# A change to a kernel

A Trainium2 kernel in Tile for eight cores. Each change is traced through the code before it is run; then its result is given, and at the end why.

## The inputs

From the reference program:

~~~python
D_MODEL = 1024
BATCH = 1
SEQ = 2048
DEPTH = 2
CHUNK = 64
Q_BLOCK = 128
CONV_K = 4
EPS = 1e-6
GLA_HEADS = 4
GLA_DK = 64
GLA_DV = 128
GLA_QK = GLA_HEADS * GLA_DK
GLA_WIDTH = GLA_HEADS * GLA_DV
GLA_GATE_RANK = 16
GLA_GATE_TEMP = 16.0
DIFF_HEADS = 4
DIFF_DH = 64
DIFF_DV = 2 * DIFF_DH
DIFF_QK = DIFF_HEADS * 2 * DIFF_DH
DIFF_WIDTH = DIFF_HEADS * DIFF_DV
MIX_WIDTH = GLA_WIDTH + DIFF_WIDTH
GLA_CONV_WIDTH = 2 * GLA_QK + GLA_WIDTH
SPLIT_SIZES = (GLA_QK, GLA_QK, GLA_WIDTH, GLA_GATE_RANK, GLA_WIDTH,
               DIFF_QK, DIFF_QK, DIFF_WIDTH, DIFF_WIDTH)
IN_WIDTH = 2 * GLA_QK + 2 * GLA_WIDTH + GLA_GATE_RANK + 2 * DIFF_QK + 2 * DIFF_WIDTH
kernel_name = "hybrid_gla_diffattn_adaln_trunk"
_drawn_inputs = setup_float32
def setup_float32(seed: int = 0) -> dict:
    key = jax.random.key(0)
    ks = jax.random.split(key, 18)
    f32 = jnp.float32
    L, D = DEPTH, D_MODEL
    n = lambda k, s, sc: (jax.random.normal(k, s, f32) * sc)
    return {
        "x": n(ks[0], (BATCH, SEQ, D), 1.0),
        "c": n(ks[1], (BATCH, D), 1.0),
        "w_ada": n(ks[2], (L, D, 3 * D), 0.5 * D ** -0.5),
        "b_ada": n(ks[3], (L, 3 * D), 0.02),
        "norm_g": 1.0 + n(ks[4], (L, D), 0.02),
        "w_in": n(ks[5], (L, D, IN_WIDTH), D ** -0.5),
        "conv_w": n(ks[6], (L, CONV_K, GLA_CONV_WIDTH), CONV_K ** -0.5),
        "w_gk": n(ks[7], (L, GLA_GATE_RANK, GLA_QK), GLA_GATE_RANK ** -0.5),
        "b_gk": n(ks[8], (L, GLA_QK), 0.1),
        "gla_norm_g": 1.0 + n(ks[9], (L, GLA_DV), 0.02),
        "qn_g": 1.0 + n(ks[10], (L, DIFF_DH), 0.02),
        "kn_g": 1.0 + n(ks[11], (L, DIFF_DH), 0.02),
        "lam_q1": n(ks[12], (L, DIFF_DH), 0.1),
        "lam_k1": n(ks[13], (L, DIFF_DH), 0.1),
        "lam_q2": n(ks[14], (L, DIFF_DH), 0.1),
        "lam_k2": n(ks[15], (L, DIFF_DH), 0.1),
        "diff_norm_g": 1.0 + n(ks[16], (L, DIFF_DV), 0.02),
        "w_out": n(ks[17], (L, MIX_WIDTH, D), MIX_WIDTH ** -0.5),
    }
def setup_float32(seed=0):
    import zlib
    import numpy as np
    out = dict(_drawn_inputs(seed))
    spreads = {}
    factors = {'b_ada': 2.755,
     'norm_g': 8.0,
     'w_gk': 3.956,
     'b_gk': 8.0,
     'gla_norm_g': 8.0,
     'qn_g': 8.0,
     'kn_g': 8.0,
     'lam_q1': 8.0,
     'lam_k1': 8.0,
     'lam_q2': 8.0,
     'lam_k2': 8.0,
     'diff_norm_g': 8.0}
    for name, (base, spread) in spreads.items():
        noise = np.random.default_rng([zlib.crc32(name.encode()), seed]).standard_normal(out[name].shape)
        drawn = base * np.exp(spread * noise) if base else spread * noise
        out[name] = __import__('jax').numpy.asarray(drawn.astype(out[name].dtype))
    for name, factor in factors.items():
        out[name] = (out[name] * factor).astype(out[name].dtype)
    return out
def setup_inputs():
    return {k: jnp.asarray(v).astype(jnp.bfloat16) for k, v in setup_float32(0).items()}
~~~

## The kernel

This version passes the check below.

~~~python
import math
import numpy as np
import concourse.bass as bass
from concourse import mybir
F32, BF16, F16 = mybir.dt.float32, mybir.dt.bfloat16, mybir.dt.float16
AF = mybir.ActivationFunctionType
OP = mybir.AluOpType
AX = mybir.AxisListType
EPS = 1e-6
GROUPS = [list(range(8))]
def input_shard_spec():
    eight = ("core_a", "core_b", "hbm")
    return {
        "x": (None, eight, None),
        "w_ada": (None, None, eight),
        "b_ada": (None, eight),
    }
def _tables():
    ident = np.eye(128, dtype=np.float32)
    t = np.arange(128)
    same = (t[:, None] // 64) == (t[None, :] // 64)
    suf = (same & (t[:, None] > t[None, :])).astype(np.float32)
    chunk = np.zeros((128, 2), np.float32)
    chunk[:64, 0] = 1
    chunk[64:, 1] = 1
    common = np.concatenate([ident, suf, chunk], axis=1)
    per = np.zeros((8, 128, 256 + 8), np.float32)
    for r in range(8):
        s = r % 2
        for half in range(2):
            last = 64 * (2 * s + half + 1)
            per[r, half, last:256] = -1e30
            per[r, 64 + half, last:256] = -1e30
        per[r, :, 256 + 0:256 + r] = 1.0
    ind = np.zeros((128, 128), np.float32)
    for b in (0, 64):
        ind[b, :64] = 1
        ind[b + 1, 64:] = 1
    return common, per, ind
def kernel(tc, ins, outs):
    nc = tc.nc
    V, A, P, T = nc.vector, nc.scalar, nc.gpsimd, nc.tensor
    common_np, per_np, ind_np = _tables()
    common_d = nc.inline_tensor(common_np, name="common_tab")
    per_d = nc.inline_tensor(per_np, name="percore_tab")
    ind_d = nc.inline_tensor(ind_np, name="ind_tab")
    from contextlib import ExitStack
    with ExitStack() as es:
        pool = lambda n, b, **k: es.enter_context(tc.sbuf_pool(name=n, bufs=b, **k))
        cst = pool("cst", 1)
        wp = pool("wp", 1)
        lay = pool("lay", 1)
        wk = pool("wk", 2)
        sm = pool("sm", 4)
        psS = es.enter_context(tc.psum_pool(name="psS", bufs=2))
        psM = es.enter_context(tc.psum_pool(name="psM", bufs=3))
        psO = es.enter_context(tc.psum_pool(name="psO", bufs=1))
        A.preload_act_table_set("exp_and_others")
        es.enter_context(tc.manual_schedule(engines={mybir.EngineType.PE}))
        pid_sp = nc.sync.partition_id()
        pid_v = nc.vector.partition_id()
        def bcast(ap1d, n):
            return ap1d.unsqueeze(0).broadcast_to([128, n])
        T128 = lambda n: slice(n * 128, (n + 1) * 128)
        rows = cst.tile([30, 128], BF16, name="rows")
        crow = cst.tile([64, 128], BF16, name="crow")
        xb = lay.tile([128, 2, 1024], BF16, name="xb", tag="mix")
        wada = [lay.tile([128, 8, 384], BF16, name="wada0", tag="wada"), None]
        common = cst.tile([128, 258], F32, name="common")
        percore = cst.tile([128, 264], F32, name="percore")
        indf = cst.tile([128, 128], F32, name="indf")
        nc.sync.dma_start(out=rows[0:8], in_=ins["c"][0].rearrange("(k p) -> k p", p=128))
        nc.scalar.dma_start(out=xb[:, 0], in_=ins["x"][0][0:128, :])
        nc.sync.dma_start(out=rows[8:14], in_=ins["b_ada"].rearrange("l (j p) -> (l j) p", p=128))
        nc.scalar.dma_start(out=xb[:, 1], in_=ins["x"][0][128:256, :])
        nc.sync.dma_start(out=rows[14:30], in_=ins["norm_g"].rearrange("l (k p) -> (l k) p", p=128))
        nc.sync.dma_start(out=common[:], in_=common_d[:, :])
        nc.sync.dma_start(out=wada[0][:], in_=ins["w_ada"][0].rearrange("(k p) c -> p k c", p=128))
        nc.sync.dma_start(out=crow[:], in_=ins["conv_w"].rearrange("l j (t p) -> (l j t) p", p=128))
        CH = [(2064, 512), (1552, 512), (2576, 512), (0, 512), (512, 512), (1024, 16), (1040, 512), (3088, 512)]
        DK, DQ, DV, GQK, GV, GLR, GZ, DZ = range(8)
        def load_win(l, tiles, cis):
            for ci in cis:
                o, n = CH[ci]
                t = wp.tile([128, 8, n], BF16, name=f"win{ci}", tag=f"win{ci}")
                nc.sync.dma_start(out=t[:], in_=ins["w_in"][l].rearrange("(k p) c -> p k c", p=128)[:, :, o:o + n])
                tiles[ci] = t
            return tiles
        def load_wout(l):
            t = wp.tile([128, 8, 1024], BF16, name="wout", tag="wout")
            nc.sync.dma_start(out=t[:], in_=ins["w_out"][l].rearrange("(k p) c -> p k c", p=128))
            return t
        gts = {}
        def flat_bcast(n, w):
            t = cst.tile([128, 2, w], BF16, name=n + "_b")
            nc.sync.dma_start(out=t[:].rearrange("p l d -> p (l d)"), in_=ins[n][:, :].rearrange("l d -> (l d)").unsqueeze(0).broadcast_to([128, 2 * w]))
            gts[n] = t
        win = load_win(0, {}, [DK])
        for n in ("kn_g", "qn_g"):
            flat_bcast(n, 64)
        load_win(0, win, [DQ, DV])
        nc.sync.dma_start(out=percore[:], in_=per_d[bass.ds(pid_sp, 1), :, :].rearrange("o p f -> p (o f)"))
        nc.sync.dma_start(out=indf[:], in_=ind_d[:, :])
        load_win(0, win, [GQK, GLR])
        gkwA = cst.tile([17, 2, 256], BF16, name="gkwA")
        nc.sync.dma_start(out=gkwA[0:16], in_=ins["w_gk"].rearrange("l r c -> r l c"))
        nc.sync.dma_start(out=gkwA[16:17], in_=ins["b_gk"][:, :].unsqueeze(0))
        for n in ("lam_q1", "lam_k1", "lam_q2", "lam_k2"):
            flat_bcast(n, 64)
        load_win(0, win, [GV])
        flat_bcast("gla_norm_g", 128)
        flat_bcast("diff_norm_g", 128)
        load_win(0, win, [GZ, DZ])
        ident = common[:, 0:128]
        identb = cst.tile([128, 128], BF16, name="identb")
        V.tensor_copy(identb[:], ident)
        ident16 = cst.tile([128, 128], F16, name="ident16")
        V.tensor_copy(ident16[:], ident)
        suf16 = cst.tile([128, 130], F16, name="suf16")
        V.tensor_copy(suf16[:], common[:, 128:258])
        negh = cst.tile([128, 16], F32, name="negh")
        V.memset(negh[:], -0.5)
        def psm(dt=F32):
            return psM.tile([128, 512], dt, name="mm", tag="mm")
        def psb():
            return psS.tile([128, 1024], F32, name="S")
        po_all = psO.tile([128, 4, 128], F32, name="O")
        def rsqrt(out, in_, scale, bias):
            n = in_.shape[1]
            P.tensor_scalar(out, in_, scale, bias, op0=OP.mult, op1=OP.add)
            P.tensor_tensor(out, out, negh[:, 0:n], op=OP.pow)
        pr = psm(BF16)
        T.transpose(pr[:, 0:30], rows[:], identb[0:30, 0:30])
        prm = cst.tile([128, 30], F32, name="prm")
        V.tensor_copy(prm[:], pr[:, 0:30])
        badaT = prm[:, 8:14].rearrange("p (l j) -> p l j", l=2)
        ngT = prm[:, 14:30].rearrange("p (l k) -> p l k", l=2)
        ct = cst.tile([128, 8], F32, name="ct")
        A.activation(ct[:], prm[:, 0:8], AF.Tanh, scale=0.5)
        V.tensor_scalar(ct[:], ct[:], 0.5, 0.5, op0=OP.mult, op1=OP.add)
        cact = cst.tile([128, 8], F16, name="cact")
        V.tensor_tensor(cact[:], ct[:], prm[:, 0:8], op=OP.mult)
        mods = {}
        def do_mod(l):
            ps = psm()
            for j in range(3):
                for k in range(8):
                    T.matmul(ps[:, j:j + 1], lhsT=wada[l][:, k, T128(j)], rhs=cact[:, k:k + 1], start=(k == 0), stop=(k == 7))
            m = cst.tile([128, 3], F32, name=f"modm{l}")
            V.tensor_tensor(m[:], ps[:, 0:3], badaT[:, l, :], op=OP.add)
            every = cst.tile([128, 8, 3], F32, name=f"mode{l}")
            with tc.collective(replica_groups=GROUPS, shared_outs=[every[:]], sems=1, stream="mod") as cc:
                (recv,) = cc.sems
                cc.remote_dma_broadcast_einops(every[:], m[:], remote_sem=recv, repeat="R p f -> S p R f")
                cc.wait_inc(recv, 16, acquire=[every[:]])
            mods[l] = [every[:].rearrange("p r j -> p (r j)"), None]
        def mod_g1(l):
            mf = mods[l][0]
            g1 = cst.tile([128, 8], F32, name=f"g1_{l}")
            V.scalar_tensor_tensor(g1[:], mf[:, 8:16], 1.0, ngT[:, l, :], op0=OP.add, op1=OP.mult)
            mods[l][1] = g1
        xf = lay.tile([128, 2, 1024], F32, name="xf")
        def norm_x(src, a, halves=1):
            ss = sm.tile([128, 2], F32, name="ss")
            junk = wk.tile([128, 1024], F32, name="junk", tag="nS")
            w = 1024 // halves
            for h in range(halves):
                A.activation(junk[:, h * w:(h + 1) * w], src[:, a, h * w:(h + 1) * w], AF.Square, accum_out=ss[:, h:h + 1])
            rs = sm.tile([128, 1], F32, name="rs")
            if halves == 2:
                P.tensor_tensor(ss[:, 0:1], ss[:, 0:1], ss[:, 1:2], op=OP.add)
            rsqrt(rs[:], ss[:, 0:1], 1.0 / 1024, EPS)
            xn = wk.tile([128, 1024], F32, name="xn", tag=f"P{a}")
            V.tensor_scalar(xn[:], src[:, a, :], rs[:], None, op0=OP.mult)
            return xn
        def xn_T(xn):
            ps = psb()
            for k in range(8):
                T.transpose(ps[:, T128(k)], xn[:, T128(k)], ident)
            return ps
        def hT_evac(hT, a, ps, mf, g1):
            for k in range(8):
                if k % 8 in (1, 4, 6):
                    A.activation(hT[:, k, T128(a)], ps[:, T128(k)], AF.Identity, scale=g1[:, k:k + 1], bias=mf[:, k:k + 1])
                else:
                    V.tensor_scalar(hT[:, k, T128(a)], ps[:, T128(k)], g1[:, k:k + 1], mf[:, k:k + 1], op0=OP.mult, op1=OP.add)
        def new_hT():
            return lay.tile([128, 8, 256], F16, name="hT", tag="hT")
        maskb = cst.tile([128, 256], BF16, name="maskb")
        ind = cst.tile([128, 128], BF16, name="ind")
        cw = cst.tile([128, 64], F32, name="cw")
        msk = percore[:, 256:264]
        do_mod(0)
        xns = [norm_x(xb, a) for a in range(2)]
        xps = [xn_T(xns[a]) for a in range(2)]
        pr2 = psm(BF16)
        T.transpose(pr2[:, 0:64], crow[:], identb[0:64, 0:64])
        V.tensor_copy(cw[:], pr2[:, 0:64])
        mod_g1(0)
        hT = new_hT()
        for a in range(2):
            hT_evac(hT, a, xps[a], *mods[0])
        for l in range(2):
            mf, g1 = mods[l]
            if l == 0:
                wada[1] = lay.tile([128, 8, 384], BF16, name="wada1", tag="wada")
                nc.sync.dma_start(out=wada[1][:], in_=ins["w_ada"][1].rearrange("(k p) c -> p k c", p=128))
            wo = load_wout(l)
            lam_init = 0.8 - 0.6 * math.exp(-0.3 * l)
            kg = lay.tile([128, 64], F32, name="kg", tag="kg")
            V.scalar_tensor_tensor(kg[:], gts["qn_g"][:, l, :], 0.125, gts["kn_g"][:, l, :], op0=OP.mult, op1=OP.mult)
            mine = lay.tile([128, 8, 640], F16, name="mine", tag="mine")
            qn = lay.tile([128, 2, 512], F16, name="qn", tag="qn")
            kn = lay.tile([128, 2, 512], F16, name="kn", tag="kn")
            mv = mine[:].rearrange("p (h s) f -> p h s f", s=2)
            def proj(ci, a, out):
                for k in range(8):
                    T.matmul(out, lhsT=hT[:, k, T128(a)], rhs=win[ci][:, k, :], start=(k == 0), stop=(k == 7))
            def qknorm(ci, a, ps):
                sq = wk.tile([128, 512], F32, name="sq", tag="t2k", bufs=3)
                A.activation(sq[:], ps, AF.Square)
                ss = sm.tile([128, 8], F32, name="ss8")
                V.tensor_reduce(ss[:], sq[:].rearrange("p (g d) -> p g d", d=64), axis=AX.X, op=OP.add)
                rs = sm.tile([128, 8], F32, name="rs8")
                rsqrt(rs[:], ss[:], 1.0 / 64, EPS)
                pv = ps.rearrange("p (g d) -> p g d", d=64)
                rb = rs[:].unsqueeze(2).broadcast_to([128, 8, 64])
                if ci == DQ:
                    V.tensor_tensor(qn[:, a, :].rearrange("p (g d) -> p g d", d=64), pv, rb, op=OP.mult)
                else:
                    kt = wk.tile([128, 8, 64], F32, name="kt", tag="t2k", bufs=3)
                    V.tensor_tensor(kt[:], pv, rb, op=OP.mult)
                    V.tensor_tensor(kn[:, a, :].rearrange("p (g d) -> p g d", d=64), kt[:],
                                    kg[:].unsqueeze(1).broadcast_to([128, 8, 64]), op=OP.mult)
            def qk_T(ci, a):
                src = kn if ci == DK else qn
                ps = psm(F16)
                for h in range(4):
                    T.transpose(ps[:, T128(h)], src[:, a, T128(h)], ident16[:])
                pv = ps[:].rearrange("p (h f) -> p h f", h=4)
                if ci == DK:
                    A.copy(mv[:, :, 0, T128(a)], pv)
                    V.tensor_copy(mv[:, :, 1, T128(a)], pv)
                else:
                    V.tensor_copy(mv[:, :, a, 256:384], pv)
            def v_proj(a):
                ps = psm()
                proj(DV, a, ps[:])
                pv = ps[:].rearrange("p (h f) -> p h f", h=4)
                A.copy(mv[:, :, 0, 384 + a * 128:512 + a * 128], pv)
                V.tensor_copy(mv[:, :, 1, 384 + a * 128:512 + a * 128], pv)
            uT = lay.tile([128, 8, 259], F16, name="uT", tag="uT")
            def u_proj(c2):
                ps = psm()
                for cc_ in range(2):
                    ct = c2 * 2 + cc_
                    wt = win[GQK] if ct < 4 else win[GV]
                    for k in range(8):
                        T.matmul(ps[:, cc_ * 256:(cc_ + 1) * 256], lhsT=wt[:, k, T128(ct % 4)], rhs=hT[:, k, :], start=(k == 0), stop=(k == 7))
                A.copy(uT[:, c2 * 2:c2 * 2 + 2, 3:259], ps[:].rearrange("p (c t) -> p c t", c=2))
            psK = psb()
            for a in range(2):
                proj(DK, a, psK[:, a * 512:(a + 1) * 512])
                qknorm(DK, a, psK[:, a * 512:(a + 1) * 512])
            psQ = psb()
            for a in range(2):
                proj(DQ, a, psQ[:, a * 512:(a + 1) * 512])
                qknorm(DQ, a, psQ[:, a * 512:(a + 1) * 512])
            v_proj(0)
            qk_T(DK, 0)
            v_proj(1)
            qk_T(DK, 1)
            u_proj(0)
            qk_T(DQ, 0)
            u_proj(1)
            qk_T(DQ, 1)
            E = lay.tile([128, 8, 640], F16, name="E", tag="E")
            with tc.collective(replica_groups=GROUPS, shared_outs=[E[:]], sems=1, stream="qkv") as cc:
                (recv,) = cc.sems
                cc.remote_dma_broadcast_einops(E[:], mine[:], remote_sem=recv, rearrange="R p S f -> S p R f")
                cc.wait_inc(recv, 16, acquire=[E[:]])
            u_proj(2)
            u_proj(3)
            halo_s = lay.tile([128, 8, 3], F16, name="halo_s", tag="halo_s")
            V.tensor_copy(halo_s[:], uT[:, :, 256:259])
            halo = lay.tile([128, 9, 24], F16, name="halo", tag="halo")
            V.memset(halo[:, 0, :], 0.0)
            with tc.collective(replica_groups=GROUPS, shared_outs=[halo[:, 1:9, :]], sems=1, stream="halo") as cc:
                (recv,) = cc.sems
                cc.remote_dma_broadcast_einops(halo[:, 1:9, :], halo_s[:].rearrange("p c t -> p (c t)"), remote_sem=recv,
                                               repeat="R p f -> S p R f")
                cc.wait_inc(recv, 16, acquire=[halo[:, 1:9, :]])
            dg = lay.tile([128, 4, 8, 128], BF16, name="dg", tag="dgr")
            for j in range(4):
                for t in range(2):
                    P.tensor_tensor(dg[:, j, t * 4:(t + 1) * 4], ident16[:].unsqueeze(1).broadcast_to([128, 4, 128]),
                                    cw[:, l * 32 + j * 8 + t * 4:l * 32 + j * 8 + t * 4 + 4].unsqueeze(2).broadcast_to([128, 4, 128]), op=OP.mult)
            if l == 0:
                for a in range(2):
                    P.tensor_copy(xf[:, a, :], xb[:, a, :])
            lt = sm.tile([128, 2, 64], F32, name="lt", bufs=1)
            for j in range(2):
                P.tensor_tensor(lt[:, j, :], gts[f"lam_q{j + 1}"][:, l, :], gts[f"lam_k{j + 1}"][:, l, :], op=OP.mult)
            ld = sm.tile([128, 2], F32, name="ld")
            V.tensor_reduce(ld[:], lt[:], axis=AX.X, op=OP.add)
            le = sm.tile([128, 2], F32, name="le")
            A.activation(le[:], ld[:], AF.Exp)
            nlam = cst.tile([128, 1], F32, name=f"nlam{l}")
            V.tensor_scalar(nlam[:], le[:, 1:2], le[:, 0:1], lam_init, op0=OP.subtract, op1=OP.subtract)
            ogs = lay.tile([128, 2, 128], F32, name="ogs", tag="ogs")
            P.tensor_scalar(ogs[:, 0], gts["gla_norm_g"][:, l, :], 0.5, None, op0=OP.mult)
            P.tensor_scalar(ogs[:, 1], gts["diff_norm_g"][:, l, :], 0.5 * (1.0 - lam_init), None, op0=OP.mult)
            if l == 0:
                V.tensor_copy(maskb[:], percore[:, 0:256])
                V.tensor_copy(ind[:], indf[:])
            def silu2_ps(out, ps_ap, n):
                e = wk.tile([128, 512], F32, name="sile", tag="t2k", bufs=3)
                A.activation(e[:, 0:n], ps_ap, AF.Tanh, scale=0.5)
                V.scalar_tensor_tensor(out, e[:, 0:n], 1.0, ps_ap, op0=OP.add, op1=OP.mult)
            hold = {}
            ls = lay.tile([128, 2, 256], F16, name="ls", tag="ls")
            dec = lay.tile([128, 2, 256], F16, name="dec", tag="dec")
            an = lay.tile([128, 2, 4], F32, name="an", tag="an")
            acum = lay.tile([128, 2, 4], F32, name="acum", tag="acum")
            qT = lay.tile([128, 2, 256], F16, name="qT", tag="qT")
            kd = lay.tile([128, 2, 256], F16, name="kd", tag="kd")
            ks = lay.tile([128, 2, 256], F16, name="ks", tag="ks")
            vv = lay.tile([128, 2, 512], F16, name="vv", tag="vv")
            st = lay.tile([128, 2, 4, 128], F32, name="st", tag="st")
            s16 = lay.tile([128, 2, 4, 128], F16, name="s16", tag="s16")
            G = lay.tile([128, 2, 2, 512], F16, name="G", tag="G")
            mix = lay.tile([128, 2, 2, 512], F16, name="mix", tag="mix")
            gb = lay.tile([128, 1024], F32, name="gb", tag="gb")
            def gate1():
                glrT = lay.tile([17, 256], F16, name="glrT", tag="glrT")
                V.memset(glrT[:], 1.0)
                ps = psm()
                for k in range(8):
                    T.matmul(ps[0:16, 0:256], lhsT=win[GLR][:, k, :], rhs=hT[:, k, :], start=(k == 0), stop=(k == 7))
                V.tensor_copy(glrT[0:16, :], ps[0:16, 0:256])
                return glrT
            def gate2(glrT):
                gx = psm()
                for a in range(2):
                    T.matmul(gx[:, a * 256:(a + 1) * 256], lhsT=glrT[:, T128(a)], rhs=gkwA[:, l, :], start=True, stop=True)
                gab = wk.tile([128, 512], F32, name="gab", tag="t2k", bufs=3)
                A.activation(gab[:], gx[:], AF.Abs)
                A.activation(gab[:], gab[:], AF.Exp, scale=-1.0)
                A.activation(gab[:], gab[:], AF.Ln, bias=1.0)
                V.scalar_tensor_tensor(ls[:].rearrange("p a c -> p (a c)"), gx[:], 0.0, gab[:], op0=OP.min, op1=OP.subtract)
            def gate3():
                sfx = psm()
                for a in range(2):
                    T.matmul(sfx[:, a * 256:(a + 1) * 256], lhsT=suf16[:, 0:128], rhs=ls[:, a, :], start=True, stop=True)
                A.activation(dec[:].rearrange("p a c -> p (a c)"), sfx[:], AF.Exp, scale=1.0 / 16)
                bend = psm()
                for pp in range(2):
                    for a in range(2):
                        T.matmul(bend[:, pp * 4 + a * 2:pp * 4 + a * 2 + 2], lhsT=ls[:, a, T128(pp)],
                                 rhs=suf16[:, 128:130], start=True, stop=True)
                A.activation(an[:].rearrange("p a c -> p (a c)"), bend[:, 0:8], AF.Exp, scale=1.0 / 16)
                P.tensor_copy(acum[:, :, 0], an[:, :, 0])
                for n in range(1, 4):
                    P.tensor_tensor(acum[:, :, n], acum[:, :, n - 1], an[:, :, n], op=OP.mult)
            def conv_q():
                V.tensor_copy(uT[:, :, 0:3], halo[:, bass.ds(pid_v, 1), :].rearrange("p o (c t) -> p (o c) t", t=3))
                ps = psm()
                for ct in range(2):
                    for j in range(4):
                        T.matmul(ps[:, ct * 256:(ct + 1) * 256], lhsT=dg[:, j, ct, :], rhs=uT[:, ct, j:j + 256], start=(j == 0), stop=(j == 3))
                silu2_ps(qT[:].rearrange("p a c -> p (a c)"), ps[:], 512)
            def conv_k():
                ps = psm()
                for a in range(2):
                    for ct in range(2):
                        for j in range(4):
                            T.matmul(ps[:, a * 256 + ct * 128:a * 256 + (ct + 1) * 128], lhsT=uT[:, 2 + ct, a * 128 + j:a * 128 + j + 128],
                                     rhs=dg[:, j, 2 + ct, :], start=(j == 0), stop=(j == 3))
                silu2_ps(ks[:].rearrange("p a c -> p (a c)"), ps[:], 512)
                V.tensor_tensor(kd[:], ks[:], dec[:], op=OP.mult)
            def conv_v(a):
                ps = psm()
                for ct in range(4):
                    for j in range(4):
                        T.matmul(ps[:, T128(ct)], lhsT=uT[:, 4 + ct, a * 128 + j:a * 128 + j + 128], rhs=dg[:, j, 4 + ct, :],
                                 start=(j == 0), stop=(j == 3))
                silu2_ps(vv[:, a, :], ps[:], 512)
            def states(a):
                for c in range(2):
                    n = a * 2 + c
                    ps = psm()
                    for pp in range(2):
                        for hh in range(2):
                            h = pp * 2 + hh
                            T.matmul(ps[hh * 64:(hh + 1) * 64, T128(pp)],
                                     lhsT=kd[c * 64:(c + 1) * 64, a, h * 64:(h + 1) * 64], rhs=vv[c * 64:(c + 1) * 64, a, T128(h)],
                                     start=True, stop=True)
                    for pp in range(2):
                        u = ps[:, T128(pp)]
                        if n == 0:
                            V.tensor_copy(st[:, pp, 0, :], u)
                        else:
                            V.scalar_tensor_tensor(st[:, pp, n, :], st[:, pp, n - 1, :], an[:, pp, n:n + 1], u, op0=OP.mult, op1=OP.add)
            def state_ag():
                gs = lay.tile([128, 258], F32, name="gs", tag="ks")
                V.tensor_copy(gs[:, 0:256].rearrange("p (a f) -> p a f", a=2), st[:, :, 3, :])
                V.tensor_copy(gs[:, 256:258], acum[:, :, 3])
                gr = lay.tile([128, 8, 258], F32, name="gr", tag="dgr")
                with tc.collective(replica_groups=GROUPS, shared_outs=[gr[:]], sems=1, stream="state") as cc:
                    (recv,) = cc.sems
                    cc.remote_dma_broadcast_einops(gr[:], gs[:], remote_sem=recv, repeat="R p f -> S p R f")
                    cc.wait_inc(recv, 16, acquire=[gr[:]])
                return gr
            def prefix(gr):
                af = lay.tile([128, 8, 2], F32, name="af", tag="af")
                V.tensor_scalar(af[:], gr[:, :, 256:258], -1.0, None, op0=OP.add)
                V.tensor_tensor(af[:], af[:], msk.unsqueeze(2).broadcast_to([128, 8, 2]), op=OP.mult)
                V.tensor_scalar(af[:], af[:], 1.0, None, op0=OP.add)
                wr = lay.tile([128, 8, 2], F32, name="wr", tag="wr")
                V.memset(wr[:, 6, :], 1.0)
                for r in range(5, -1, -1):
                    V.tensor_tensor(wr[:, r, :], wr[:, r + 1, :], af[:, r + 1, :], op=OP.mult)
                V.tensor_tensor(wr[:, 0:7], wr[:, 0:7], msk[:, 0:7].unsqueeze(2).broadcast_to([128, 7, 2]), op=OP.mult)
                sin = lay.tile([128, 2, 128], F32, name="sin", tag="ls")
                for pp in range(2):
                    for r in range(7):
                        u = gr[:, r, T128(pp)]
                        if r == 0:
                            V.tensor_scalar(sin[:, pp, :], u, wr[:, r, pp:pp + 1], None, op0=OP.mult)
                        else:
                            V.scalar_tensor_tensor(sin[:, pp, :], u, wr[:, r, pp:pp + 1], sin[:, pp, :], op0=OP.mult, op1=OP.add)
                for pp in range(2):
                    for n in range(4):
                        V.scalar_tensor_tensor(s16[:, pp, n, :], sin[:, pp, :], acum[:, pp, n:n + 1], st[:, pp, n, :], op0=OP.mult, op1=OP.add)
            def gproj(bi, a):
                ps = psm()
                proj((GZ, DZ)[bi], a, ps[:])
                z = wk.tile([128, 512], F32, name="zs", tag="t2k", bufs=3)
                silu2_ps(z[:], ps[:], 512)
                P.tensor_tensor(G[:, bi, a, :].rearrange("p (h f) -> p h f", h=4), z[:].rearrange("p (h f) -> p h f", h=4),
                                ogs[:, bi, :].unsqueeze(1).broadcast_to([128, 4, 128]), op=OP.mult)
            def gate_bc(hlf):
                ps = psm()
                for j in range(4):
                    tt = 16 + hlf * 4 + j
                    T.matmul(ps[:, T128(j)], lhsT=mf[:, tt:tt + 1].broadcast_to([128, 128]), rhs=ident, start=True, stop=True)
                A.copy(gb[:, hlf * 512:(hlf + 1) * 512], ps[:])
            def gla_out(a, hh):
                ps = psm()
                for pp in range(2):
                    for c in range(2):
                        T.matmul(ps[c * 64:(c + 1) * 64, T128(pp)],
                                 lhsT=qT[hh * 64:(hh + 1) * 64, pp, a * 128 + c * 64:a * 128 + (c + 1) * 64],
                                 rhs=s16[hh * 64:(hh + 1) * 64, pp, a * 2 + c, :], start=True, stop=True)
                sq = wk.tile([128, 512], F32, name="sq", tag="t2k", bufs=3)
                ss = sm.tile([128, 2], F32, name="ss4")
                for pp in range(2):
                    A.activation(sq[:, T128(pp)], ps[:, T128(pp)], AF.Square, accum_out=ss[:, pp:pp + 1])
                rs = sm.tile([128, 2], F32, name="rs4")
                rsqrt(rs[:], ss[:], 1.0 / 128, 4096.0 * EPS)
                for pp in range(2):
                    h = pp * 2 + hh
                    V.scalar_tensor_tensor(mix[:, 0, a, T128(h)], ps[:, T128(pp)], rs[:, pp:pp + 1], G[:, 0, a, T128(h)], op0=OP.mult, op1=OP.mult)
            def mix_T(bi, a):
                pt = psm(F16)
                for h in range(4):
                    T.transpose(pt[:, T128(h)], mix[:, bi, a, T128(h)], ident16[:])
                A.copy(hold["mixT"][:, bi * 4:bi * 4 + 4, T128(a)], pt[:].rearrange("p (h f) -> p h f", h=4))
            osend = lay.tile([128, 8, 128], F16, name="osend", tag="qn")
            tl_ = {}
            def s_pair(i, pc):
                nk = (i + 1) * 256
                npc = (nk + 1023) // 1024
                if pc == 0:
                    tl_[i] = dict(nS=[wk.tile([128, 2048], F32, name="nS") for _ in range(2)], mx=[sm.tile([128, 2], F32, name="mx") for _ in range(2)])
                d = tl_[i]
                w = min(1024, nk - pc * 1024)
                pss = [psb(), psb()]
                pbs = [slice(0, 64), slice(64, 128)]
                for q in range(0, w, 512):
                    sl = (pc * 1024 + q) // 256
                    ww = min(512, w - q)
                    last = pc * 1024 + q + ww == nk
                    for m in range(2):
                        T.matmul(pss[m][:, q:q + ww], lhsT=E[pbs[m], i, 256:384], rhs=E[pbs[m], sl:sl + ww // 256, 0:256],
                                 start=True, stop=not last, skip_group_check=True)
                    if last:
                        for m in range(2):
                            T.matmul(pss[m][:, q + ww - 256:q + ww], lhsT=ind[pbs[m], :], rhs=maskb[pbs[m], :], start=False, stop=True, skip_group_check=True)
                for m in range(2):
                    mx = d["mx"][m]
                    V.tensor_scalar(d["nS"][m][:, pc * 1024:pc * 1024 + w], pss[m][:, 0:w], -1.0, None if pc == 0 else mx[:, pc - 1:pc],
                                    op0=OP.mult, op1=OP.min, accum_out=mx[:, pc:pc + 1])
                if pc == npc - 1:
                    d["P"], d["l"] = [], []
                    for m in range(2):
                        pm = wk.tile([128, 2048], F16, name=f"P{m}")
                        ls_ = sm.tile([128, 1], F32, name=f"ls{m}")
                        A.activation(pm[:, 0:nk], d["nS"][m][:, 0:nk], AF.Exp, scale=-1.0, bias=d["mx"][m][:, npc - 1:npc], accum_out=ls_[:])
                        d["P"].append(pm)
                        d["l"].append(ls_)
                    cf = sm.tile([128, 1], F32, name="cf")
                    V.reciprocal(cf[:], d["l"][1][:])
                    V.scalar_tensor_tensor(cf[:], cf[:], d["l"][0][:], nlam[:], op0=OP.mult, op1=OP.mult)
                    D = wk.tile([128, 128], BF16, name="D")
                    V.tensor_scalar(D[:], ident16[:], cf[:], None, op0=OP.mult)
                    d["D"] = D
                    el = sm.tile([128, 1], F32, name="el")
                    P.tensor_tensor(el[:], d["l"][0][:], d["l"][0][:], op=OP.mult)
                    P.tensor_scalar(el[:], el[:], EPS, None, op0=OP.mult)
                    d["el"] = el
            ng = [0]
            def combine(i, b4):
                d = tl_[i]
                nb = (i + 1) * 2
                n4 = min(4, nb - b4)
                pa = psm()
                for j in range(n4):
                    b = b4 + j
                    T.matmul(pa[:, T128(j)], lhsT=d["P"][0][:, T128(b)], rhs=ident16[:], start=True, stop=False)
                    T.matmul(pa[:, T128(j)], lhsT=d["P"][1][:, T128(b)], rhs=d["D"][:], start=False, stop=True)
                at = wk.tile([128, 512], BF16, name="AT", bufs=3)
                ng[0] += 1
                if ng[0] % 4 == 0:
                    V.tensor_copy(at[:, 0:n4 * 128], pa[:, 0:n4 * 128])
                else:
                    A.copy(at[:, 0:n4 * 128], pa[:, 0:n4 * 128])
                return (i, b4, at)
            def av(g):
                i, b4, at = g
                d = tl_[i]
                nb = (i + 1) * 2
                po = po_all[:, i % 4, :]
                for j in range(min(4, nb - b4)):
                    b = b4 + j
                    T.matmul(po, lhsT=at[:, T128(j)], rhs=E[:, b // 2, 384 + (b % 2) * 128:512 + (b % 2) * 128],
                             start=(b == 0), stop=(b == nb - 1), skip_group_check=True)
                if b4 + 4 >= nb:
                    sq = wk.tile([128, 512], F32, name="sq", tag="t2k", bufs=3)
                    so = sm.tile([128, 1], F32, name="so")
                    A.activation(sq[:, 0:128], po, AF.Square, accum_out=so[:])
                    ro = sm.tile([128, 1], F32, name="ro")
                    rsqrt(ro[:], so[:], 1.0 / 128, d["el"][:])
                    V.tensor_scalar(osend[:, i, :], po, ro[:], None, op0=OP.mult)
            def f_states():
                states(0)
                states(1)
                hold["gr"] = state_ag()
                hold["mixT"] = lay.tile([128, 8, 256], F16, name="mixT", tag="uT")
            fill = [lambda: gate2(hold["glr"]), gate3, conv_q, conv_k, lambda: conv_v(0), lambda: conv_v(1), f_states,
                    lambda: gproj(0, 0), lambda: gproj(0, 1), lambda: gate_bc(0), lambda: gate_bc(1), lambda: gproj(1, 0)]
            if l == 0:
                fill.append(lambda: do_mod(1))
            fill += [lambda: prefix(hold["gr"])] + [(lambda a=a, hh=hh: gla_out(a, hh)) for a in range(2) for hh in range(2)]
            fill += [lambda: mix_T(0, 0), lambda: mix_T(0, 1)]
            hold["glr"] = gate1()
            fill.pop(0)()
            pend, ready = [], []
            def group():
                prev = hold.get("prev")
                g = combine(*ready.pop(0)) if ready else None
                if prev is not None:
                    av(prev)
                hold["prev"] = g
            pairs = [(i, pc) for i in range(7, -1, -1) for pc in range((i + 4) // 4)]
            for si, (i, pc) in enumerate(pairs):
                s_pair(i, pc)
                for _ in range(2):
                    if ready:
                        group()
                    if fill:
                        fill.pop(0)()
                ready += pend
                pend = []
                if (i + 1) * 256 <= (pc + 1) * 1024:
                    pend = [(i, b4) for b4 in range(0, (i + 1) * 2, 4)]
            ready += pend
            while ready:
                group()
                if fill:
                    fill.pop(0)()
            group()
            orecv = lay.tile([128, 8, 128], F16, name="orecv", tag="kn")
            with tc.collective(replica_groups=GROUPS, shared_outs=[orecv[:]], sems=1, stream="o") as cc:
                (recv,) = cc.sems
                cc.remote_dma_broadcast_einops(orecv[:], osend[:], remote_sem=recv, rearrange="R p S f -> S p R f")
                cc.wait_inc(recv, 16, acquire=[orecv[:]])
            while fill:
                fill.pop(0)()
            gproj(1, 1)
            if l == 0:
                win = load_win(1, {}, [DK, DQ, DV, GQK, GLR, GV, GZ, DZ])
            def outp(a, k0, ps):
                for k in range(k0, k0 + 4):
                    for hlf in range(2):
                        T.matmul(ps[:, hlf * 512:(hlf + 1) * 512], lhsT=hold["mixT"][:, k, T128(a)], rhs=wo[:, k, hlf * 512:(hlf + 1) * 512],
                                 start=(k == 0), stop=(k == 7), skip_group_check=True)
            yps = [psb(), psb()]
            for a in range(2):
                outp(a, 0, yps[a])
            ov = orecv[:].rearrange("p (h s) f -> p h s f", s=2)
            for a in range(2):
                V.tensor_tensor(mix[:, 1, a, :].rearrange("p (h f) -> p h f", h=4), ov[:, :, a, :],
                                G[:, 1, a, :].rearrange("p (h f) -> p h f", h=4), op=OP.mult)
            for a in range(2):
                mix_T(1, a)
            if l == 1:
                xo = lay.tile([128, 2, 1024], BF16, name="xo", tag="mine")
            xns = []
            for a in range(2):
                outp(a, 4, yps[a])
                for hlf in range(2):
                    hs = slice(hlf * 512, (hlf + 1) * 512)
                    yt = wk.tile([128, 512], F32, name="yt", tag="t2k", bufs=3)
                    V.tensor_tensor(yt[:], yps[a][:, hs], gb[:, hs], op=OP.mult)
                    if l == 0:
                        V.tensor_tensor(xf[:, a, hs], xf[:, a, hs], yt[:], op=OP.add)
                    else:
                        V.tensor_tensor(xo[:, a, hs], xf[:, a, hs], yt[:], op=OP.add)
                        yr = wp.tile([128, 8, 512], BF16, name=f"yr{a}{hlf}", tag=f"win{a * 2 + hlf}")
                        with tc.collective(replica_groups=GROUPS, shared_outs=[yr[:]], sems=1, stream=f"y{a}{hlf}") as cc:
                            (recv,) = cc.sems
                            cc.remote_dma_broadcast_einops(yr[:], xo[:, a, hs], remote_sem=recv, repeat="R p f -> S p R f")
                            cc.wait_inc(recv, 16, acquire=[yr[:]])
                        nc.sync.dma_start(out=outs[0][0].rearrange("(r a p) d -> p a r d", r=8, a=2)[:, a, :, hs], in_=yr[:])
                if l == 0:
                    xns.append(norm_x(xf, a, 2))
            if l == 0:
                mod_g1(1)
                xps = [xn_T(xns[a]) for a in range(2)]
                hT = new_hT()
                for a in range(2):
                    hT_evac(hT, a, xps[a], *mods[1])
~~~

## The check

Each version is built for the chip and then run in the instruction-level simulator with its race detector on. The run must end, and the outputs must be finite and agree with the reference within bounds. A version can fail by a data race, a semaphore race, a deadlock, NaN or inf, wrong values, a read of memory that it has not written, or a refusal by the build. The simulator fills memory that was never written with NaN and refuses most reads of bytes that still belong to an earlier tile. Tile gives a tile its slot at its first write; tiles of one tag take their slots in the order in which the code first writes them, while other ready work may be reordered; a deadlock over slots is found when the kernel is built. The race detector takes semaphore waits and drains, with what follows from them, as order. Queue order serves between TensorE's matmuls and transposes, except in the row-tile case below; on another engine it does not order a compute instruction's write after an earlier compute instruction's read, whatever the distance. It also counts as data races, when nothing orders them, two engines on one PSUM bank and 32-partition quadrant, reads included; two matmuls from different row tiles of one tiling mode into one bank and quadrant; and two Pool instructions in which different Q7 cores both read or both write the same 16 partitions, the cores being counted from each operand's start partition. A wait on an engine's compute instruction covers its earlier compute instructions. Most reads of SBUF or PSUM bytes last written under another tensor's name are refused, padding included.

## Change 1, to the kernel above

~~~diff
--- before.py
+++ after.py
@@ -124,7 +124,6 @@
             return psM.tile([128, 512], dt, name="mm", tag="mm")
         def psb():
             return psS.tile([128, 1024], F32, name="S")
-        po_all = psO.tile([128, 4, 128], F32, name="O")
         def rsqrt(out, in_, scale, bias):
             n = in_.shape[1]
             P.tensor_scalar(out, in_, scale, bias, op0=OP.mult, op1=OP.add)
@@ -181,11 +180,11 @@
         def hT_evac(hT, a, ps, mf, g1):
             for k in range(8):
                 if k % 8 in (1, 4, 6):
-                    A.activation(hT[:, k, T128(a)], ps[:, T128(k)], AF.Identity, scale=g1[:, k:k + 1], bias=mf[:, k:k + 1])
+                    A.activation(hT[:, a, k, :], ps[:, T128(k)], AF.Identity, scale=g1[:, k:k + 1], bias=mf[:, k:k + 1])
                 else:
-                    V.tensor_scalar(hT[:, k, T128(a)], ps[:, T128(k)], g1[:, k:k + 1], mf[:, k:k + 1], op0=OP.mult, op1=OP.add)
+                    V.tensor_scalar(hT[:, a, k, :], ps[:, T128(k)], g1[:, k:k + 1], mf[:, k:k + 1], op0=OP.mult, op1=OP.add)
         def new_hT():
-            return lay.tile([128, 8, 256], F16, name="hT", tag="hT")
+            return lay.tile([128, 2, 8, 128], F16, name="hT", tag="hT")
         maskb = cst.tile([128, 256], BF16, name="maskb")
         ind = cst.tile([128, 128], BF16, name="ind")
         cw = cst.tile([128, 64], F32, name="cw")
@@ -215,7 +214,7 @@
             mv = mine[:].rearrange("p (h s) f -> p h s f", s=2)
             def proj(ci, a, out):
                 for k in range(8):
-                    T.matmul(out, lhsT=hT[:, k, T128(a)], rhs=win[ci][:, k, :], start=(k == 0), stop=(k == 7))
+                    T.matmul(out, lhsT=hT[:, a, k, :], rhs=win[ci][:, k, :], start=(k == 0), stop=(k == 7))
             def qknorm(ci, a, ps):
                 sq = wk.tile([128, 512], F32, name="sq", tag="t2k", bufs=3)
                 A.activation(sq[:], ps, AF.Square)
@@ -256,16 +255,13 @@
                     ct = c2 * 2 + cc_
                     wt = win[GQK] if ct < 4 else win[GV]
                     for k in range(8):
-                        T.matmul(ps[:, cc_ * 256:(cc_ + 1) * 256], lhsT=wt[:, k, T128(ct % 4)], rhs=hT[:, k, :], start=(k == 0), stop=(k == 7))
+                        T.matmul(ps[:, cc_ * 256:(cc_ + 1) * 256], lhsT=wt[:, k, T128(ct % 4)], rhs=hT[:, :, k, :], start=(k == 0), stop=(k == 7))
                 A.copy(uT[:, c2 * 2:c2 * 2 + 2, 3:259], ps[:].rearrange("p (c t) -> p c t", c=2))
-            psK = psb()
-            for a in range(2):
-                proj(DK, a, psK[:, a * 512:(a + 1) * 512])
-                qknorm(DK, a, psK[:, a * 512:(a + 1) * 512])
-            psQ = psb()
-            for a in range(2):
-                proj(DQ, a, psQ[:, a * 512:(a + 1) * 512])
-                qknorm(DQ, a, psQ[:, a * 512:(a + 1) * 512])
+            for ci in (DK, DQ):
+                for a in range(2):
+                    ps = psb()[:, 0:512] if ci == DK else psm()[:]
+                    proj(ci, a, ps)
+                    qknorm(ci, a, ps)
             v_proj(0)
             qk_T(DK, 0)
             v_proj(1)
@@ -330,13 +326,13 @@
             s16 = lay.tile([128, 2, 4, 128], F16, name="s16", tag="s16")
             G = lay.tile([128, 2, 2, 512], F16, name="G", tag="G")
             mix = lay.tile([128, 2, 2, 512], F16, name="mix", tag="mix")
-            gb = lay.tile([128, 1024], F32, name="gb", tag="gb")
+            gb = lay.tile([128, 1024], F32, name="gb", tag="mine")
             def gate1():
                 glrT = lay.tile([17, 256], F16, name="glrT", tag="glrT")
                 V.memset(glrT[:], 1.0)
                 ps = psm()
                 for k in range(8):
-                    T.matmul(ps[0:16, 0:256], lhsT=win[GLR][:, k, :], rhs=hT[:, k, :], start=(k == 0), stop=(k == 7))
+                    T.matmul(ps[0:16, 0:256], lhsT=win[GLR][:, k, :], rhs=hT[:, :, k, :], start=(k == 0), stop=(k == 7))
                 V.tensor_copy(glrT[0:16, :], ps[0:16, 0:256])
                 return glrT
             def gate2(glrT):
@@ -465,7 +461,7 @@
                 pt = psm(F16)
                 for h in range(4):
                     T.transpose(pt[:, T128(h)], mix[:, bi, a, T128(h)], ident16[:])
-                A.copy(hold["mixT"][:, bi * 4:bi * 4 + 4, T128(a)], pt[:].rearrange("p (h f) -> p h f", h=4))
+                A.copy(hold["mixT"][:, a, bi * 4:bi * 4 + 4, :], pt[:].rearrange("p (h f) -> p h f", h=4))
             osend = lay.tile([128, 8, 128], F16, name="osend", tag="qn")
             tl_ = {}
             def s_pair(i, pc):
@@ -530,23 +526,27 @@
                 i, b4, at = g
                 d = tl_[i]
                 nb = (i + 1) * 2
-                po = po_all[:, i % 4, :]
+                if b4 == 0:
+                    d["po"] = psO.tile([128, 128], F32, name="O")
+                po = d["po"][:]
                 for j in range(min(4, nb - b4)):
                     b = b4 + j
                     T.matmul(po, lhsT=at[:, T128(j)], rhs=E[:, b // 2, 384 + (b % 2) * 128:512 + (b % 2) * 128],
                              start=(b == 0), stop=(b == nb - 1), skip_group_check=True)
                 if b4 + 4 >= nb:
-                    sq = wk.tile([128, 512], F32, name="sq", tag="t2k", bufs=3)
+                    ob = wk.tile([128, 128], F32, name="ob")
+                    V.tensor_copy(ob[:], po)
+                    sq = wk.tile([128, 128], F16, name="sqo", bufs=1)
                     so = sm.tile([128, 1], F32, name="so")
-                    A.activation(sq[:, 0:128], po, AF.Square, accum_out=so[:])
+                    A.activation(sq[:], ob[:], AF.Square, accum_out=so[:])
                     ro = sm.tile([128, 1], F32, name="ro")
                     rsqrt(ro[:], so[:], 1.0 / 128, d["el"][:])
-                    V.tensor_scalar(osend[:, i, :], po, ro[:], None, op0=OP.mult)
+                    V.tensor_scalar(osend[:, i, :], ob[:], ro[:], None, op0=OP.mult)
             def f_states():
                 states(0)
                 states(1)
                 hold["gr"] = state_ag()
-                hold["mixT"] = lay.tile([128, 8, 256], F16, name="mixT", tag="uT")
+                hold["mixT"] = lay.tile([128, 2, 8, 128], F16, name="mixT", tag="uT")
             fill = [lambda: gate2(hold["glr"]), gate3, conv_q, conv_k, lambda: conv_v(0), lambda: conv_v(1), f_states,
                     lambda: gproj(0, 0), lambda: gproj(0, 1), lambda: gate_bc(0), lambda: gate_bc(1), lambda: gproj(1, 0)]
             if l == 0:
@@ -593,7 +593,7 @@
             def outp(a, k0, ps):
                 for k in range(k0, k0 + 4):
                     for hlf in range(2):
-                        T.matmul(ps[:, hlf * 512:(hlf + 1) * 512], lhsT=hold["mixT"][:, k, T128(a)], rhs=wo[:, k, hlf * 512:(hlf + 1) * 512],
+                        T.matmul(ps[:, hlf * 512:(hlf + 1) * 512], lhsT=hold["mixT"][:, a, k, :], rhs=wo[:, k, hlf * 512:(hlf + 1) * 512],
                                  start=(k == 0), stop=(k == 7), skip_group_check=True)
             yps = [psb(), psb()]
             for a in range(2):
@@ -605,7 +605,7 @@
             for a in range(2):
                 mix_T(1, a)
             if l == 1:
-                xo = lay.tile([128, 2, 1024], BF16, name="xo", tag="mine")
+                xo = lay.tile([128, 2, 1024], BF16, name="xo", tag="E")
             xns = []
             for a in range(2):
                 outp(a, 4, yps[a])
~~~

### Trace

1. The diff, in order.
 - `po_all` ([128,4,128] F32, psO) goes.
 - `hT` becomes [128,2,8,128]. `hT_evac`, `proj`, `u_proj` and `gate1` are re-indexed.
 - DK and DQ projections: DK takes `psb()[:, 0:512]` for each a, and DQ takes `psm()[:]`.
 - `gb` moves to tag "mine".
 - `mixT` becomes [128,2,8,128], with writes in `mix_T` and reads in `outp`.
 - `av`: a `psO` tile [128,128] for each i, a copy `ob` in F32, the Square output `sqo` in F16 with bufs=1, and `osend` computed from `ob`.
 - `xo` moves from tag "mine" to tag "E".

2. hT layout. Writes are `hT[:, a, k, :]`, 128 columns, for a=0,1 and k=0..7, so all 2048 elements are covered. `proj` reads `hT[:, a, k, :]`, the same [128,128] block. `u_proj` reads `hT[:, :, k, :]`, which is [128,2,128] with steps 1024 and 1, into 256 output columns. Element (a,t) goes to column a*128+t, the old token order. Is a moving operand with two free dims legal against a flat output? `rhs=E[pbs[m], sl:sl + ww // 256, 0:256]` has that form, and partitions still come from dim 0 alone. `gate1` matches too. No old-form index of hT is left: `gproj` goes through `proj`. Closed.

3. Projections. psS has 2 slots of 2 banks, psM 3 banks and psO 1: 4+3+1 = 8 banks. DK a=0 and a=1 take both psS slots, which the two `xps` tiles held; they free after `hT_evac`, which is needed for hT anyway. DQ a=0, DQ a=1 and `v_proj(0)` take the three mm slots. `qk_T(DK,0)` waits for DQ a=0, whose readers are the Square on ACT and the V multiply after reduce and `rsqrt`. Does any of them need a later PE instruction? They read `sq`, `ss`, `rs`, `ps` and the constant `negh` only, so no cycle. The t2k order stays sq, kt, sq, kt, sq, sq over 3 slots, each freed by V. Only columns 0:512 of each psb tile are read. Closed.

4. gb in "mine". Order of first writes in the tag: mine(l0), gb(l0), mine(l1), gb(l1). `mine` is 8*640*2 = 10240 bytes and gb is 4096. gb(l0) is first written by `A.copy(gb[:, hlf * 512...` in the fill. The last reader of mine(l0) is the qkv send. Could gb overwrite a send still in flight, since `cc.wait_inc(recv, 16, acquire=[E[:]])` covers arrivals and not necessarily departures? The tile release depends on every accessor, the send included. The kernel already relies on that: `osend` shares tag "qn" with qn(l1), whose write has no arrival proving that peers took the `osend` data. mine(l1) is written in `qk_T`, after hT(l1), after xf, after every `yt` read of gb. Both gb halves are written before `yt`. No cycle, no stale bytes.

5. xo in "E". xo is 2*1024*2 = 4096 bytes in E's 10240. Its first write, in l=1, follows mix(1), orecv and osend, hence all local reads of E(l1) by `s_pair` and `av`. All remote writes into E(l1) have arrived by its wait, and no later collective targets E. Each `xo[:, a, hs]` is written just before its send. Closed.

6. mixT. `hold["mixT"][:, a, bi * 4:bi * 4 + 4, :]` is [128,4,128], matching `pt`. `outp` reads `[:, a, k, :]`, with k=0..3 from bi=0 and 4..7 from bi=1. Size 4096 fits uT's 4144 bytes. uT's last reads (conv_v) precede. Closed.

7. po tiles. Groups run i=7: b4=0,4,8,12; i=6: 0,4,8,12; i=3: 0,4; i=0: 0. `if b4 == 0` makes the tile before any later group of that i. First trip, i=7: start at b=0, stop at b=15, then `V.tensor_copy(ob[:], po)`. The first matmul of i=6 waits for that copy. Does the copy wait on a later PE instruction? It needs an `ob` slot out of 2, freed by the `osend` write two i earlier, which needs so, ro and el, all past work. i=0 has nb=2, so one group both starts and ends it. PE order is fixed and acyclic. A start at b=0 clears the bank's bits, but only one accumulation lives in it. After the last matmul only V reads the bank, ordered by the tile's dependencies. Closed.

8. Space: `ob` adds 2*512 bytes and `sqo` 256, while gb's own 4096 goes. Net shrink. `accum_out=so` stays F32 beside an F16 output, the form `pm` with `ls_` already has.

9. `sqo` range. The changed lines are `sq = wk.tile([128, 128], F16, name="sqo", bufs=1)` and `A.activation(sq[:], ob[:], AF.Square, accum_out=so[:])`. F16 ends at 65504, so |ob| above 256 overflows. How large is ob? It is not normalised; `ro` comes after. hT carries norm_g times 8, so v has standard deviation near 8.4, with extremes near 40 over a million elements. The softmax is sharp (qn_g and kn_g times 8 each put scores at a spread near 64), so l0 and l1 stay near 1 to 2, and rows of P are close to one-hot.

10. The second map is weighted by `cf` = l0/l1 * nlam, with `nlam = exp(ld1) - exp(ld0) - lam_init`. Each lam vector has spread 0.1*8 = 0.8. A product has 0.64, and a sum of 64 has 0.64*8 = 5.1. So each of four exponents (two layers, two terms) has spread about 5. A value of 1.6 already gives a factor 5, and 5*40 plus the first map's part reaches about 256. A value of 4 gives 55 and typical ob near 460, whose square is 2e5. Chance that none of the four exceeds about 1.6: near 0.62^4, or 15 percent. The actual draw cannot be computed on paper, but overflow is the likelier case.

11. What follows from an overflow? `so` adds the fp32 results (the Trainium skill's page on ScalarE activation tables), so `ro`, computed from `so`, and `osend`, read from F32 `ob`, stay finite. `sqo` is read by nobody. The output is therefore not spoiled, but an inf written into `sqo` would be an inf on the way. The Trainium skill does not say whether the F16 write saturates. The earlier code kept this Square in F32, and its mask is a finite -1e30.

12. Ranking. Layouts, slots, tags and banks close, with no race or cycle found. The one open fault is the F16 Square of an unnormalised value, which needs a lambda factor above roughly 5 to 8 and a check that notices non-finite intermediates. It would first be met in the first `av` epilogues of a layer whose lambda is large. The forecast is an inf in `sqo`, with a pass as the near alternative.

Verdict before the run: it produces NaN or inf (chance of passing: 44 in 100).

### Result

The version passed the check.

## Why change 1 passed

A near version was refused by the build:

~~~text
ValueError: Not enough space for pool "sm" with 2.375 kb per partition, max_allocated=0 in MemoryType.SB. There was 2.28125 kb per partition left
Pool allocated at kernel.py:57
~~~

From that version to this one:

~~~diff
--- before.py
+++ after.py
@@ -327,5 +327,5 @@
             G = lay.tile([128, 2, 2, 512], F16, name="G", tag="G")
             mix = lay.tile([128, 2, 2, 512], F16, name="mix", tag="mix")
-            gb = lay.tile([128, 1024], F32, name="gb", tag="gb")
+            gb = lay.tile([128, 1024], F32, name="gb", tag="mine")
             def gate1():
                 glrT = lay.tile([17, 256], F16, name="glrT", tag="glrT")
@@ -606,5 +606,5 @@
                 mix_T(1, a)
             if l == 1:
-                xo = lay.tile([128, 2, 1024], BF16, name="xo", tag="mine")
+                xo = lay.tile([128, 2, 1024], BF16, name="xo", tag="E")
             xns = []
             for a in range(2):
~~~

The tight place is SBUF space. `ob` adds two 512-byte buffers and `sqo` 256 bytes, 1280 bytes per partition. The near version keeps `gb` under `tag="gb"`, and the build refuses it: pool "sm" needs 2.375 KiB and 2.28125 KiB remain, 96 bytes short. "sm" is merely the last SBUF pool opened; the growth is in "wk".

The line that makes room is `gb = lay.tile([128, 1024], F32, name="gb", tag="mine")`. Its 4096 bytes fit in the 10240 of `mine`, so the change shrinks by 2816 bytes net. The rule, that tiles of one tag share slots sized to the largest, comes from the language's description; the shortage comes from the message.

Sharing is sound because `mine` is last used by the qkv send, on which its release depends, and `mine` of l=1 is first written after the `yt` reads of `gb`.

The second hunk goes with it. With `xo` left in "mine", its first write would wait for `gb` to be released. The fourth `yt` needs one of three t2k slots, freed only by an `xo` write, yet it must still read `gb`: a likely slot deadlock, not run. In "E", `xo` comes after every local read of E, and E's arrivals are covered by `acquire=[E[:]]`.

On a chip. No chip run of this version is shown, and a pass in the simulator leaves that open.

The trace in hindsight. Step 12 went wrong. It took `sq = wk.tile([128, 128], F16, name="sqo", bufs=1)` and turned the possible overflow of steps 9 and 10 into the forecast. Step 11 had already found the deciding facts: nothing reads `sqo`, `so` sums fp32 results, and `osend` is computed from F32 `ob`. The check printed asks that the outputs be finite; that an inf in an unread tile also fails was assumed. Step 10's 15 percent is an estimate over unknown draws. No run shows whether any square passed 65504, or what the F16 write then does, so the pass does not settle that.

Step 8 had the right sign but no sum: 4096 against 1280, a saving of 2816 bytes. It did not ask whether the growth would fit without the retag, which the near run answers. Step 5 cleared the new home of `xo` but missed why it had to leave "mine" once `gb` lived there. Step 4 rested partly on another tag's reuse; the release rule it also cited is what closes it. It names only `qk_T` as the writer of `mine` of l=1, but `v_proj(0)` writes it first, still after `hT` of l=1 and so after the reads of `gb`.

To carry over. When a tile moves into a shared single-slot tag, follow every later tile of that tag to its first write and see whether the moved tile is still to be read there. A narrower scratch dtype matters to the outputs only through what reads the scratch.
